# A change to a kernel

A Trainium2 kernel in Tile for eight cores. Each change is traced through the code before it is run; then its result is given, and at the end why.

## The inputs

From the reference program:

~~~python
D_MODEL = 1024
BATCH = 1
SEQ = 512
DEPTH = 1
PLE_DIM = 256
GDN_HEADS = 4
GDN_DK = 128
GDN_DV = 128
CONV_WIDTH = 4
MLSTM_HEADS = 4
MLSTM_DQK = 64
MLSTM_DV = 128
CHUNK = 64
D_FF = -(-(8 * D_MODEL) // (3 * 256)) * 256
GDN_QK = GDN_HEADS * GDN_DK
GDN_V = GDN_HEADS * GDN_DV
ML_QK = MLSTM_HEADS * MLSTM_DQK
ML_V = MLSTM_HEADS * MLSTM_DV
IN_SIZES = (GDN_QK, GDN_QK, GDN_V, GDN_V, GDN_HEADS, GDN_HEADS,
            ML_QK, ML_QK, ML_V, ML_V, MLSTM_HEADS, MLSTM_HEADS,
            D_MODEL, D_MODEL)
IN_WIDTH = 2 * GDN_QK + 2 * GDN_V + 2 * GDN_HEADS + 2 * ML_QK + 2 * ML_V + 2 * MLSTM_HEADS + 2 * D_MODEL
CONV_CH = 2 * GDN_QK + GDN_V
NORM_EPS = 1e-6
kernel_name = 'hybrid_gdn_mlstm_ple'
_drawn_inputs = setup_float32
def setup_float32(seed: int = 0) -> dict:
    key = jax.random.key(0)
    ks = jax.random.split(key, 24)
    f32 = jnp.float32
    L, D = DEPTH, D_MODEL
    def nrm(k, shape, scale):
        return jax.random.normal(k, shape, f32) * scale
    def gain(k, shape):
        return 1.0 + 0.05 * jax.random.normal(k, shape, f32)
    dt0 = jnp.exp(jax.random.uniform(ks[5], (L, GDN_HEADS), f32, np.log(1e-3), np.log(1e-1)))
    return {
        'x': jax.random.normal(ks[0], (BATCH, SEQ, D), f32),
        'p': jax.random.normal(ks[1], (DEPTH, BATCH, SEQ, PLE_DIM), f32),
        'g_mix': gain(ks[2], (L, D)),
        'w_in': nrm(ks[3], (L, D, IN_WIDTH), D ** -0.5),
        'conv_w': nrm(ks[4], (L, CONV_WIDTH, CONV_CH), CONV_WIDTH ** -0.5),
        'a_log': jnp.log(jax.random.uniform(ks[6], (L, GDN_HEADS), f32, 1.0, 16.0)),
        'dt_bias': dt0 + jnp.log(-jnp.expm1(-dt0)),
        'gdn_norm': gain(ks[7], (L, GDN_DV)),
        'ml_i_bias': nrm(ks[8], (L, MLSTM_HEADS), 0.1),
        'ml_f_bias': jnp.linspace(3.0, 6.0, MLSTM_HEADS, dtype=f32)[None, :] + nrm(ks[9], (L, MLSTM_HEADS), 0.1),
        'ml_norm': gain(ks[10], (L, MLSTM_HEADS, MLSTM_DV)),
        'w_branch_a': nrm(ks[11], (L, GDN_V, D), GDN_V ** -0.5),
        'w_branch_b': nrm(ks[12], (L, ML_V, D), ML_V ** -0.5),
        'w_out': nrm(ks[13], (L, D, D), D ** -0.5),
        'g_ffn': gain(ks[14], (L, D)),
        'w1': nrm(ks[15], (L, D, D_FF), D ** -0.5),
        'w3': nrm(ks[16], (L, D, D_FF), D ** -0.5),
        'w2': nrm(ks[17], (L, D_FF, D), D_FF ** -0.5),
        'g_ple': gain(ks[18], (L, D)),
        'w_ple_gate': nrm(ks[19], (L, D, D), D ** -0.5),
        'w_ple': nrm(ks[20], (L, PLE_DIM, D), PLE_DIM ** -0.5),
        'g_final': gain(ks[21], (D,)),
    }
def setup_float32(seed=0):
    import zlib
    import numpy as np
    out = dict(_drawn_inputs(seed))
    spreads = {}
    factors = {'gdn_norm': 3.594, 'ml_i_bias': 64.0, 'ml_norm': 3.879, 'g_ple': 25.762}
    for name, (base, spread) in spreads.items():
        noise = np.random.default_rng([zlib.crc32(name.encode()), seed]).standard_normal(out[name].shape)
        drawn = base * np.exp(spread * noise) if base else spread * noise
        out[name] = __import__('jax').numpy.asarray(drawn.astype(out[name].dtype))
    for name, factor in factors.items():
        out[name] = (out[name] * factor).astype(out[name].dtype)
    return out
def setup_inputs():
    return {k: jnp.asarray(v).astype(jnp.bfloat16) for k, v in setup_float32(0).items()}
~~~

## The kernel

This version passes the check below. Parts that the changes do not touch are left out, as marked.

~~~python
from contextlib import ExitStack
import ml_dtypes
import numpy as np
import concourse.bass as bass
from concourse import mybir
from concourse.libnrt import PhysicalAddress, get_dma_mask_from_physical, logical_to_physical_core_id
A = mybir.AluOpType
AF = mybir.ActivationFunctionType
BF = mybir.dt.bfloat16
F32 = mybir.dt.float32
HEAD = ("core_a", "core_b")
ALL = ("core_a", "core_b", "hbm")
QUAD = ("core_b", "hbm")
EPS = 1e-6
BIG = 1e30
def input_shard_spec():
    return {
        "p": (None, None, ALL, None),
        "a_log": (None, HEAD),
        "dt_bias": (None, HEAD),
        "ml_i_bias": (None, HEAD),
        "ml_f_bias": (None, HEAD),
        "ml_norm": (None, HEAD, None),
        "w1": (None, None, QUAD),
        "w3": (None, None, QUAD),
        "w2": (None, QUAD, None),
    }
def _constants():
    r = np.arange(128)
    p, f = r[:, None], r[None, :]
    one = np.ones((128, 128), np.float32)
    blocks = {"ident": (p == f) * one, "ones": one, "U": (p <= f) * one, "nU": -1.0 * (p <= f)}
    blocks["mE2"] = np.where(p >= f, 0.0, -BIG)
    blocks["mbig"] = np.where(p <= f, 0.0, BIG)
# ... lines 35 to 40 left out
    return list(blocks), np.concatenate(list(blocks.values()), axis=1).astype(ml_dtypes.bfloat16)
def kernel(tc, ins, outs):
    nc = tc.nc
    names, c_np = _constants()
    c_d = nc.inline_tensor(c_np, name="cbf")
    with (
        tc.sbuf_pool(name="sb", bufs=1) as sb,
        tc.psum_pool(name="ps", bufs=6) as pp,
        tc.psum_pool(name="pf", bufs=2) as pf,
    ):
        _body(tc, nc, ins, outs[0], sb, pp, pf, names, c_d)
def _body(tc, nc, ins, out, sb, pp, pf, cnames, c_d):
    V, S, G, T = nc.vector, nc.scalar, nc.gpsimd, nc.tensor
    cnt = [0]
    def t(shape, dt=BF, name=None):
        cnt[0] += 1
        return sb.tile(list(shape), dt, name=name or f"t{cnt[0]}")
    early, late = ExitStack(), ExitStack()
    cur = [early.enter_context(tc.sbuf_pool(name="eb", bufs=1)), early.enter_context(tc.sbuf_pool(name="we", bufs=2))]
    def e(shape, dt=BF, name=None):
        cnt[0] += 1
        return cur[0].tile(list(shape), dt, name=name or f"e{cnt[0]}")
    def w(shape, dt, name):
        return cur[1].tile(list(shape), dt, name=name)
    def ps(shape=(128, 512), dt=F32):
        cnt[0] += 1
        return pp.tile(list(shape), dt, name=f"p{cnt[0]}", tag="ps")
    def pq_(shape=(128, 512), dt=F32):
        cnt[0] += 1
        return pf.tile(list(shape), dt, name=f"f{cnt[0]}", tag="pf")
    def mm(o, l, r, start=True, stop=True):
        return T.matmul(o, l, r, start=start, stop=stop, skip_group_check=True)
    nosync = mybir.DependencyInfo(mybir.DependencyClass.NoSync, mybir.DependencyReason.DATA)
    table = [None, []]
    def after(one, *others):
        for o in others:
            if o is not None:
                tc.add_manual_dep(one.ins, o.ins.name, nosync, reason="order")
        return one
    def use_table(name):
        table[:] = [after(S.preload_act_table_set(name), table[0], *table[1]), []]
    def act(o, i, func, **kw):
        one = S.activation(o, i, func, **kw)
        if func in (AF.Exp, AF.Ln, AF.Tanh, AF.Silu):
            after(one, table[0])
            table[1].append(one)
        return one
    cpA = lambda o, i: act(o, i, AF.Copy)
    cpV = lambda o, i: V.tensor_copy(o, i)
    TT, TS, STT = V.tensor_tensor, V.tensor_scalar, V.scalar_tensor_tensor
    W = ins["w_in"][0].rearrange("(k p) n -> p k n", p=128)
    ld = nc.sync.dma_start
    ld2 = G.dma_start
    wz = t((128, 512), BF, "wz")
    V.memset(wz[:], 0.0)
    prow0 = t((8, 128), BF, "prow0")
    prow = t((12, 128), BF, "prow")
    prow2 = t((32, 128), BF, "prow2")
    V.memset(prow2[:], 0.0)
    cbf = t((128, 128 * len(cnames)), BF, "cbft")
    C = {n: cbf[:, 128 * i : 128 * i + 128] for i, n in enumerate(cnames)}
    ident, ones, U, nU = C["ident"], C["ones"], C["U"], C["nU"]
    i64 = cbf[0:64, 0:64]
    xs = [e((128, 1024), BF, f"x{i}") for i in range(4)]
    xsq = [e((128, 1024), BF, f"xsq{i}") for i in range(2)]
    wA, wB, wC, wD = [e((128, 8, 128), BF, f"w{n}") for n in "ABCD"]
    wga, wgb = [e((128, 8, 256), BF, f"w{n}") for n in ("ga", "gb")]
    wg = t((128, 8, 5), BF, "wg")
    xo = t((64, 1024), BF, "xo")
    gsc = t((128, 4), BF, "gsc")
    po = t((64, 256), BF, "po")
    wa = t((128, 4, 1024), BF, "wa")
    wb = t((128, 4, 1024), BF, "wb")
    wo = t((128, 8, 1024), BF, "wo")
    w13 = t((128, 8, 1408), BF, "w13")
    w2 = t((128, 6, 1024), BF, "w2t")
    wpl = t((128, 2, 1024), BF, "wpl")
    gfr = t((128, 512), BF, "gfr")
    cw = ins["conv_w"][0]
    rk = lambda a: a.rearrange("(k p) n -> p k n", p=128)
    r8_ = lambda a: a.rearrange("(k p) -> k p", p=128)
    S.dma_start(out=cbf[:, 0:128], in_=c_d[:, 0:128])
    S.dma_start(out=prow0[:], in_=r8_(ins["g_mix"][0]))
    for i in range(4):
        ld(out=xs[i][:], in_=ins["x"][0, 128 * i : 128 * i + 128, :])
    pid = nc.sync.partition_id()
    allpid = nc.partition_id()
    h128 = (pid // 2) * 128
    h64 = (pid // 2) * 64
    h1 = pid // 2
    odd = pid % 2
    ld(out=prow[:], in_=cw.rearrange("w (s c) -> (w s) c", c=512)[:, bass.ds(h128, 128)])
    for i, n in enumerate(("a_log", "dt_bias", "ml_i_bias", "ml_f_bias")):
        ld2(out=gsc[:, i : i + 1], in_=ins[n][0:1, 0:1].partition_broadcast(128))
    ld(out=wg[:], in_=W[:, :, bass.ds(h1 + 2048 + odd * 1544, 5)])
    ld(out=wA[:, :, 0:64], in_=W[:, :, bass.ds(h128 + 512 + odd * (1544 - h64), 64)])
    ld(out=wA[:, :, 64:128], in_=W[:, :, bass.ds(h128 + 576 + odd * (1736 - h64), 64)])
    ld(out=cbf[:, 128:], in_=c_d[:, 128:])
    ld(out=wB[:], in_=W[:, :, bass.ds(h128 + odd * 2568, 128)])
    ld(out=wC[:], in_=W[:, :, bass.ds(h128 + 1024 + odd * 2056, 128)])
    ld(out=wD[:], in_=W[:, :, bass.ds(h128 + 1536, 128)])
    ld(out=wga[:], in_=W[:, :, bass.ds(h128 * 2 + 3600, 256)])
    ld(out=wgb[:], in_=W[:, :, bass.ds(h128 * 2 + 4624, 256)])
    ld2(out=prow2[24:25, :], in_=ins["gdn_norm"][0:1, :])
    ld2(out=prow2[25:26, :], in_=ins["ml_norm"][0, 0:1, :])
    ld2(out=prow2[0:8, :], in_=r8_(ins["g_ffn"][0]))
    ld2(out=prow2[8:16, :], in_=r8_(ins["g_ple"][0]))
    for i in range(2):
        ld2(out=gfr[64 * i : 64 * i + 64], in_=ins["g_final"][512 * i : 512 * i + 512].partition_broadcast(64))
    ld(out=xo[:], in_=ins["x"][0, bass.ds(pid * 64, 64), :])
    ld(out=po[:], in_=ins["p"][0, 0])
    for a, n in ((wa, "w_branch_a"), (wb, "w_branch_b")):
        for i in range(2):
            ld(out=a[:, 2 * i : 2 * i + 2], in_=rk(ins[n][0, 256 * i : 256 * i + 256]))
    for i in range(4):
        ld(out=wo[:, 2 * i : 2 * i + 2], in_=rk(ins["w_out"][0, 256 * i : 256 * i + 256]))
    def ffn_load(k0, nk):
        ks = slice(128 * k0, 128 * k0 + 128 * nk)
        return [
            ld(out=w13[:, k0 : k0 + nk, 0:704], in_=rk(ins["w1"][0, ks])),
            ld(out=w13[:, k0 : k0 + nk, 768:1408], in_=rk(ins["w3"][0, ks, 0:640])),
        ]
    ld(out=w13[:, :, 704:768], in_=rk(ins["w3"][0, :, 640:704]))
    ffn_load(0, 2)
    ld(out=wpl[:], in_=rk(ins["w_ple"][0]))
    use_table("natural_log_exp_and_others")
    FP = ((0, 2), (2, 2), (4, 2), (6, 2))
    gsrc = t((128, 4, 512), BF, "gsrc")
    gdst = t((128, 8, 4, 64), BF, "gdst")
    zsrc = t((128, 2, 512), BF, "zsrc")
    zdst = t((128, 8, 2, 64), BF, "zdst")
    dsrc = t((1, 512), BF, "dsrc")
    ddst = t((1, 8, 64), BF, "ddst")
    osrc = t((128, 512), BF, "osrc")
    odst = t((128, 8, 64), BF, "odst")
    HP = ((0, 1), (1, 1), (2, 2), (4, 4))
    hx = [t((128, 4, n, 64), BF, f"hx{i}") for i, (_, n) in enumerate(HP)]
    rx = t((128, 4, 64), BF, "rx")
    fdst = [t((128, 3, n, 64), BF, f"fdst{i}") for i, (_, n) in enumerate(FP)]
    ydst = [t((128, 8, 256), BF, f"ydst{i}") for i in range(2)]
    dsts = [gdst, zdst, ddst, odst, *hx, rx, *fdst, *ydst]
    sl = [slice(128 * n, 128 * n + 128) for n in range(4)]
    bcc = lambda a, n: a[:, n : n + 1].to_broadcast([128, 128])
    bc4 = lambda a: a.unsqueeze(1).to_broadcast([128, 4, 128])
    v4 = lambda a: a.rearrange("p (n c) -> p n c", n=4)
    with tc.collective(replica_groups=[list(range(8))], shared_outs=[d[:] for d in dsts], sems=4 + 4 + 1 + 4 + 4) as cc:
        semi = [0]
        def send(dst, src, at=None, **kw):
            if at is None:
                at = semi[0]
                semi[0] += 1
            s = cc.sems[at]
            inc = cc.remote_dma_broadcast_einops(dst[:], src[:], remote_sem=s, **kw)
            return lambda: cc.wait_inc(s, inc, acquire=[dst[:]])
        def arms(engines):
            for arm in tc.SwitchCoreId(engines, n=256):
                rank = arm.logical % 8
                phys = [logical_to_physical_core_id(arm.logical - rank + r, arm.node_id_4) for r in range(8)]
                to = [PhysicalAddress.from_phys(p, node_id=arm.node_id_4) for p in phys]
                mask = lambda a, b: get_dma_mask_from_physical(phys[a], phys[b])
                yield rank, to, mask
        def trade(pairs):
            mine = cc.sems[semi[0] : semi[0] + len(pairs)]
            semi[0] += len(pairs)
            for rank, to, mask in arms([mybir.EngineType.Pool]):
                for (dst, src), sem in zip(pairs, mine):
                    pieces = [
                        ([bass.Src(src(s))], [bass.Dst(dst(s), rid=to[rank ^ s].rid, pnc=to[rank ^ s].pnc, write_sem=sem.sem)])
                        for s in (1, 2, 3)
                    ]
                    cc.remote_dma_fused([bass.RemoteDMATransfer(dma_engine_mask=mask(rank, rank ^ 1), pieces=pieces)])
            return [lambda dst=dst, sem=sem: cc.wait_inc(sem, 48, acquire=[dst(s) for s in (1, 2, 3)]) for (dst, _), sem in zip(pairs, mine)]
        def warm(n):
            d = pq_()
            for _ in range(n):
                mm(d[:], wz[:, 0:128], wz[:])
        warm(7)
        epsc = t((128, 1), F32, "epsc")
        V.memset(epsc[:], EPS)
        mhalf = t((128, 4), F32, "mhalf")
        V.memset(mhalf[:], -0.5)
        ss = t((128, 4), F32, "ss")
        lrs = t((128, 4), F32, "lrs")
        rs = t((128, 4), F32, "rs")
        rhl = t((128, 8), BF, "rhl")
        hT = e((128, 8, 512), BF, "hT")
        par0 = t((128, 8), F32, "par0")
        par = t((128, 12), F32, "par")
        def square(i):
            if i % 2 == 0:
                return act(xsq[0][:], xs[i][:], AF.Square, accum_out=ss[:, i : i + 1])
            else:
                return STT(xsq[1][:], xs[i][:], 1.0, xs[i][:], A.mult, A.mult, accum_out=ss[:, i : i + 1])
        pt = pq_((128, 8), BF)
        T.transpose(pt[:], prow0[:], cbf[0:8, 0:8])
        cpV(par0[:], pt[:])
        for hf in range(2):
            pts = [ps((128, 4, 256), BF) for _ in range(2)]
            for i in (2 * hf, 2 * hf + 1):
                if i < 3:
                    square(i)
                for k in range(8):
                    T.transpose(pts[k // 4][:, k % 4, 128 * (i % 2) : 128 * (i % 2) + 128], xs[i][:, 128 * k : 128 * k + 128], ident)
            for k in range(8):
                o, i_ = hT[:, k, 256 * hf : 256 * hf + 256], pts[k // 4][:, k % 4]
                if k < 4:
                    evac = TS(o, i_, par0[:, k : k + 1], None, A.mult)
                else:
                    act(o, i_, AF.Copy, scale=par0[:, k : k + 1])
        sq_ = after(square(3), evac)
        d = pq_()
        order = [None]
        def chain(one):
            order[0] = after(one, order[0])
        for _ in range(5):
            chain(mm(d[:], wz[:, 0:128], xs[3][:, 0:512]))
        pg = ps((128, 4, 5))
        pA = ps()
        prs = ps()
        def gates(ns):
            for n in ns:
                for k in range(8):
                    chain(mm(pg[:, n], hT[:, k, sl[n]], wg[:, k], k == 0, k == 7))
        def first(ks):
            for k in ks:
                chain(mm(pA[:], wA[:, k], hT[:, k], k == 0, k == 7))
        act(lrs[:], ss[:], AF.Ln, scale=1.0 / 1024, bias=epsc[:])
        TS(lrs[:], lrs[:], -0.5, None, A.mult)
        act(rs[:], lrs[:], AF.Exp)
        cpV(rhl[:, 0:4], rs[:])
        rlo = TT(rhl[:, 4:8], rs[:], rhl[:, 0:4], A.subtract)
        gates((0, 1))
        first(range(4))
        gates((2, 3))
        first((4, 5))
        for n in range(4):
            chain(mm(prs[:, sl[n]], bcc(rhl, n), ident, True, False))
            chain(mm(prs[:, sl[n]], bcc(rhl, 4 + n), ident, False, True))
        first((6, 7))
        gs32 = t((128, 4), F32, "gs32")
        after(cpV(gs32[:], gsc[:]), rlo)
        zall = t((128, 4, 5), F32, "zall")
        TT(zall[:], pg[:], rs[:].unsqueeze(2).to_broadcast([128, 4, 5]), A.mult)
        z12 = t((128, 12), F32, "z12")
        cpV(z12[:, 0:4], zall[:, :, 0])
        TS(z12[:, 4:8], zall[:, :, 4], gs32[:, 1:2], -1.0, A.add, A.mult)
        TS(z12[:, 8:12], zall[:, :, 4], gs32[:, 3:4], None, A.add)
        ea = t((128, 1), F32, "ea")
        act(ea[:], gs32[:, 0:1], AF.Exp)
        az = t((128, 12), F32, "az")
        ls = t((128, 12), F32, "ls")
        act(az[:], z12[:], AF.Abs)
        act(az[:], az[:], AF.Exp, scale=-1.0)
        rsrow = e((128, 512), F32, "rsrow")
        rsr_ = cpA(rsrow[:], prs[:])
        lnz = after(act(az[:], az[:], AF.Ln, bias=1.0), rsr_)
        TS(ls[:], z12[:], 0.0, None, A.min)
        pad1 = e((128, 515), BF, "pad1")
        G.memset(pad1[:, 0:3], 0.0)
        pad1_ = TT(pad1[:, 3:515], pA[:], rsrow[:], A.mult)
        after(TT(ls[:], ls[:], az[:], A.subtract), pad1_)
        glf = t((128, 2, 4), F32, "glf")
        TS(glf[:, 0], ls[:, 4:8], ea[:], None, A.mult)
        cpV(glf[:, 1], ls[:, 8:12])
        hl = t((128, 2, 2, 4), BF, "hl")
        cpV(hl[:, :, 0], glf[:])
        hl_ = TT(hl[:, :, 1], glf[:], hl[:, :, 0], A.subtract)
        ghl, fhl = [hl[:, i].rearrange("p a b -> p (a b)") for i in range(2)]
        use_table("exp_and_others")
        pt = pq_((128, 12), BF)
        T.transpose(pt[:], prow[:], cbf[0:12, 0:12])
        after(cpV(par[:], pt[:]), sq_)
        cwq, cwk, cwv = [par[:].rearrange("p (w s) -> p s w", s=3)[:, s] for s in range(3)]
        pools = [None, None, None]
        def a_(shape, dt=BF, name=None):
            cnt[0] += 1
            return pools[0].tile(list(shape), dt, name=name or f"a{cnt[0]}")
        def w_(shape, dt, name):
            return pools[1].tile(list(shape), dt, name=name)
        def proj(wt, o, late=0, behind=None):
            for k in range(8):
                one = mm(o[:], wt[:, k], hT[:, k], k == 0, k == 7)
                if behind is not None and k == late:
                    after(one, behind)
            return o
        def hilo(x, m):
            o = a_((128, 2 * m), BF)
            cpV(o[:, 0:m], x)
            TT(o[:, m : 2 * m], x, o[:, 0:m], A.subtract)
            return o
        par2 = t((128, 32), F32, "par2")
        def params():
            pt2 = pq_((128, 32), BF)
            one = T.transpose(pt2[:], prow2[:], cbf[0:32, 0:32])
            cpV(par2[:], pt2[:])
            return one
        recv = {}
        def share(*names):
            for n in names:
                at, dst, src, pat = {
                    "d": (0, ddst, dsrc, "R p (S t) -> S p R t"),
                    "o": (1, odst, osrc, "R p (S t) -> S p R t"),
                    "z": (2, zdst, zsrc, "R p f (S t) -> S p R f t"),
                    "g": (3, gdst, gsrc, "R p f (S t) -> S p R f t"),
                }[n]
                recv[n] = send(dst, src, at=at, rearrange=pat)
        def gdn():
            kT, qT, vT, sqk, sqq, qd, egrow, Qp = [a_((128, 512), BF, n) for n in "kT qT vT sqk sqq qd egrow Qp".split()]
            E2, ET, M2, m1, ktok, kdec, aT, BT, X, XT = [a_((128, 4, 128), BF, n) for n in "E2 ET M2 m1 ktok kdec aT BT X1 XT1".split()]
            dg = [a_((128, 4, 128), BF, f"diag{i}") for i in range(3)]
            pads = [a_((128, 515), BF, "pad0"), pad1, a_((128, 515), BF, "pad2")]
            Mb = {b: a_((128, 4, 128), BF, f"Mb{b}") for b in (2, 8, 32)}
            for i, c in ((1, cwk), (0, cwq), (2, cwv)):
                if i != 1:
                    G.memset(pads[i][:, 0:3], 0.0)
                G.tensor_tensor(dg[i][:], bc4(ident), c.unsqueeze(2).to_broadcast([128, 4, 128]), A.mult)
            G.memset(gsrc[:], 0.0)
            G.memset(zsrc[:], 0.0)
            def conv(i, c, js, behind=None):
                for j in js:
                    one = after(mm(c[:], dg[i][:, j], pads[i][:, j : j + 512], j == 0, j == 3), behind)
                return one
            def silu2(c, dst):
                th = w_((128, 512), BF, "th")
                act(th[:], c[:], AF.Tanh, scale=0.5)
                STT(dst[:], th[:], 1.0, c[:], A.add, A.mult)
# ... lines 367 to 424 left out
            for n in range(4):
                STT(M2[:, n], pkk[:, sl[n]], rb[:, n : n + 1], E2[:, n], A.mult, A.mult)
            TT(m1[:], M2[:], bc4(C["l1"]), A.mult)
            pX = ps((128, 512), BF)
            for n in range(4):
                tr_ = T.transpose(pX[:, sl[n]], m1[:, n], ident)
            for one in pv_mm[2:]:
                after(one, tr_)
            TT(Mb[2][:], M2[:], bc4(C["l2"]), A.mult)
            x_ = TT(X[:], v4(pX[:]), bc4(ident), A.add)
            x1_ = after(TT(XT[:], m1[:], bc4(ident), A.add), x_)
            for b in (8, 32):
                G.tensor_tensor(Mb[b][:], M2[:], bc4(C[f"l{b}"]), A.mult)
            after(TT(ksc[:], rb[:], egc, A.mult), x1_)
            after(STT(vsc[:], rk_[:], 0.5, beta[:], A.mult, A.mult), x1_)
            G.tensor_tensor(kdec[:], ktok[:], colb(kde), A.mult)
            G.tensor_tensor(rhs[:, :, 128:256], ktok[:], colb(ksc[:]), A.mult)
            vraw = a_((128, 512), F32, "vraw")
            cpA(vraw[:], pv[:])
            G.tensor_tensor(pads[2][:, 3:515], vraw[:], rsrow[:], A.mult)
            def some(b, hop):
                if (b, hop) == (2, 1):
                    after(TT(pads[0][:, 3:515], pq[:], rsrow[:], A.mult), gate_[1])
                elif (b, hop) == (2, 2):
                    cq[0] = pq_()
                    conv(0, cq[0], (0, 1), rec[0])
                elif (b, hop) == (2, 3):
                    conv(0, cq[0], (2, 3), rec[0])
                    silu2(cq[0], qT)
                elif (b, hop) == (8, 1):
                    G.tensor_tensor(sqq[:], qT[:], qT[:], A.mult)
                    G.tensor_tensor(qd[:], qT[:], egrow[:], A.mult)
                    cq[1] = pq_()
                    conv(2, cq[1], (0, 1), rec[0])
                elif (b, hop) == (8, 2):
                    conv(2, cq[1], (2, 3), rec[0])
                    silu2(cq[1], vT)
                elif (b, hop) == (8, 3):
                    ptv = pq_((128, 4, 128), BF)
                    for n in range(4):
                        after(T.transpose(ptv[:, n], vT[:, sl[n]], ident), rec[0])
                    vtok = a_((128, 4, 128), BF, "vtok")
                    cpA(vtok[:], ptv[:])
                    G.tensor_tensor(rhs[:, :, 0:128], vtok[:], colb(vsc[:]), A.mult)
                elif (b, hop) == (32, 1):
                    pkq = pq_()
                    for n in range(4):
                        after(mm(pkq[:, sl[n]], kT[:, sl[n]], qT[:, sl[n]]), rec[0])
                    kq = a_((128, 4, 128), BF, "kq")
                    cpA(kq[:], v4(pkq[:]))
                    G.tensor_tensor(aT[:], kq[:], ET[:], A.mult)
                elif (b, hop) == (32, 2):
                    psq = pq_((1, 512))
                    after(mm(psq[:], ones[:, 0:1], sqq[:]), rec[0])
                    TS(dsrc[:], psq[:], 4 * EPS, None, A.add)
                    after(params(), rec[0])
            cq, rec = [None, None], [None]
            def mi(*a):
                rec[0] = mm(*a)
                return rec[0]
# ... lines 485 to 487 left out
            for b in (2, 8, 32):
# ... lines 489 to 527 left out
                X, XT = X2, XT2
# ... lines 529 to 564 left out
        def mlstm():
# ... lines 566 to 591 left out
            Md = a_((128, 4, 128), F32, "Md")
            TT(Md[:], v4(Mr[:]), bc4(C["mbig"]), A.add)
            pbr = ps((1, 512))
            for n in range(4):
                mm(pbr[:, sl[n]], bhl[:, n : n + 1], ident, True, False)
                mm(pbr[:, sl[n]], bhl[:, 4 + n : 5 + n], ident, False, True)
            mrow = a_((1, 512), F32, "mrow")
            TT(mrow[:], pbr[:], Mr[0:1, :], A.add)
            act(mrow[:], mrow[:], AF.Exp, scale=-1.0)
            for i, wt in enumerate((wD, wC)):
                hg = a_((128, 1), F32)
                TS(hg[:], par2[:, 24 + i : 25 + i], 0.5, None, A.mult)
                pz = proj(wt, ps())
                zs = w_((128, 512), F32, "gp")
                TT(zs[:], pz[:], rsrow[:], A.mult)
                thz = w_((128, 512), BF, "thz")
                act(thz[:], zs[:], AF.Tanh, scale=0.5)
                if i == 0:
                    TS(thz[:], thz[:], 1.0, hg[:], A.add, A.mult)
                    TT(zsrc[:, 0], thz[:], zs[:], A.mult)
                else:
                    TS(zsrc[:, 1], thz[:], 1.0, hg[:], A.add, A.mult)
            vF = a_((128, 512), BF, "vF")
            TT(vF[:], pB[:], rsrow[:], A.mult)
            pv = ps((128, 4, 128), BF)
            for n in range(4):
                T.transpose(pv[:, n], vF[:, sl[n]], ident)
            vt = a_((128, 4, 128), BF, "vt")
            cpA(vt[:], pv[:])
            Pt = []
            for i in range(4):
                n = 512 - 128 * i
                Ex = w_((128, 512), BF, "Ex")
                act(Ex[:, 0:128], Md[:, i], AF.Exp, scale=-1.0, bias=acx[:, i : i + 1])
                if n > 128:
                    act(Ex[:, 128:n], Mr[:, 128 * i + 128 :], AF.Exp, scale=-1.0, bias=acx[:, i : i + 1])
                psx = pq_()
                mm(psx[:, 0:n], mkT[:, sl[i]], mqT[:, 128 * i :])
                Pi = a_((128, n), BF, f"Pi{i}")
                TT(Pi[:], psx[:, 0:n], Ex[:, 0:n], A.mult)
                Pt.append(Pi)
            pden = ps((1, 512))
            for i in range(4):
                mm(pden[:, 128 * i :], ones[:, 0:1], Pt[i][:], i == 0, i == 3)
            pnum = ps()
            for i in range(4):
                mm(pnum[:, 128 * i :], vt[:, i], Pt[i][:], i == 0, i == 3)
            cpA(osrc[:], pnum[:])
            nden = a_((1, 512), F32, "nden")
            act(nden[:], pden[:], AF.Abs)
            TT(nden[:], nden[:], mrow[:], A.max)
            TT(dsrc[:], nden[:], nden[:], A.mult)
            share(*"doz")
            for i in range(4):
                pga = proj((wga, wgb)[i // 2][:, :, 128 * (i % 2) : 128 * (i % 2) + 128], ps())
                gp = w_((128, 512), F32, "gp")
                for c in (slice(0, 256), slice(256, 512)):
                    TT(gp[:, c], pga[:, c], rsrow[:, c], A.mult)
                    act(gsrc[:, i, c], gp[:, c], AF.Tanh, scale=0.5)
            share("g")
        keep = list(table[1]), table[0]
        semi[0] = 4
        def arm(body):
            table[:] = [keep[1], list(keep[0])]
            with tc.sbuf_pool(name=body.__name__, bufs=1) as p0, tc.sbuf_pool(name=body.__name__ + "w", bufs=2) as p1:
                pools[:] = [p0, p1, None]
                body()
        with tc.If(allpid % 2 == 0) as branch:
            arm(gdn)
        with branch.Else():
            arm(mlstm)
        pxo = pq_((128, 8, 64), BF)
        for k in range(8):
            T.transpose(pxo[:, k], xo[:, 128 * k : 128 * k + 128], i64)
        xoT = t((128, 8, 64), BF, "xoT")
        cpV(xoT[:], pxo[:])
        ppo = pq_((128, 2, 64), BF)
        for k in range(2):
            T.transpose(ppo[:, k], po[:, 128 * k : 128 * k + 128], i64)
# ... lines 671 to 676 left out
        for _ in range(9):
            warm_ = mm(d[:, 0:128], wz[:, 0:128], osrc[:, 0:128])
        pair = t((128, 128), F32, "pair")
        for i in range(2):
            TT(pair[:, 64 * i : 64 * i + 64], ident[:, 0:64], ident[:, 64:128], A.add)
        g_ffn, g_ple = par2[:, 0:8], par2[:, 8:16]
        recv["z"]()
        recv["d"]()
# ... lines 685 to 687 left out
        wpg = e((128, 8, 1024), BF, "wpg")
        fsrc = [e((128, 3, n, 64), BF, f"fsrc{i}") for i, (_, n) in enumerate(FP)]
        ysrc = [e((128, 256), BF, f"ysrc{i}") for i in range(2)]
        dv = ddst[:].rearrange("p (h j) t -> p h j t", j=2)
        sqo = e((128, 8, 64), BF, "sqo")
        sqo_ = after(TT(sqo[:], odst[:], odst[:], A.mult), poT_)
        sync = mybir.DependencyInfo(mybir.DependencyClass.Sync, mybir.DependencyReason.DATA)
        def behind(load, other):
            tc.add_manual_dep(load.ins, other.ins.name, sync, reason="behind an exchange")
        for one in ffn_load(2, 2) + ffn_load(4, 2):
            behind(one, sqo_)
        pso = ps((128, 8, 64))
        pj = pso[:].rearrange("p (h j) t -> p h j t", j=2)
        after(mm(pj[:, :, 0], C["epsgd"][0:1], dv[:, :, 0], True, False), warm_)
        after(mm(pj[:, :, 1], C["epsml"][0:1], dv[:, :, 1], False, False), warm_)
        pso_ = mm(pso[:], ones, sqo[:], False, True)
        ppw = ps()
        for k in range(2):
            for hf in range(2):
                after(mm(ppw[64 * hf : 64 * hf + 64], poT[:, k], wpl[:, k, 512 * hf : 512 * hf + 512], k == 0, k == 1), pso_)
        pwh = t((128, 512), BF, "pwh")
        rso = e((128, 8, 64), F32, "rso")
# ... lines 710 to 713 left out
        on = e((128, 8, 64), BF, "on")
# ... lines 715 to 719 left out
        for hf in range(2):
# ... lines 721 to 730 left out
        for hf in range(2):
# ... lines 732 to 747 left out
        part = [0, 1, 2, 2, 3, 3, 3, 3]
        pxf = lambda f: px2[part[f]][:, f - HP[part[f]][0]]
        def out_first(fs):
            for f in fs:
                for k in range(4):
                    mm(pxf(f), wo[:, k, 128 * f : 128 * f + 128], mx[0][:, k], k == 0 and f in (0, 1, 2, 4), False)
# ... lines 754 to 768 left out
        for one in ffn_load(6, 2):
            behind(one, hsrc_)
        def rstd(sq):
            pn = ps((128, 64))
            for k in range(8):
                mm(pn[:], ones, sq[:, k], k == 0, k == 7)
            l = w((128, 64), F32, "lnr")
            act(l[:], pn[:], AF.Ln, scale=1.0 / 1024, bias=epsc[:])
            return l
        hact = e((128, 6, 256), BF, "hact")
        GR = ((0, 5), (1, 2), (3, 4))
        accs = [[al((128, 2, 256)) for _ in range(2)] for al in (pq_, ps, ps)]
        def cols(i, c, k):
            c0 = 128 * c + (0, 768)[i]
            return w13[:, k, c0 : c0 + 128]
        def up(g, i, q, s0=0, s1=4):
            k0, nk = HP[q]
            for n, c in enumerate(GR[g]):
                if c == 5 and i == 1:
                    continue
                for k in range(k0, k0 + nk):
                    mm(accs[g][i][:, n, 64 * s0 : 64 * s1], cols(i, c, k), hx[q][:, s0:s1, k - k0, :], k == n == s0 == 0, k == 7)
        def up_all(q, *slots):
            for g in range(3):
                for i in range(2):
                    up(g, i, q, *slots)
# ... lines 795 to 844 left out
        order = [None]
        def chain(one):
            order[0] = after(one, order[0])
        def norm3(ks):
            for k in ks:
                for hf in range(2):
                    chain(mm(pn3[64 * hf : 64 * hf + 64], sq3[:, k], ones[:, 0:1], k == 0, k == 7))
        def gate(ks):
            for k in ks:
                for hf in range(2):
                    chain(mm(pgt[64 * hf : 64 * hf + 64], h3[:, k], wpg[:, k, 512 * hf : 512 * hf + 512], k == 0, k == 7))
# ... lines 856 to 876 left out
        def contract(f, js):
            for j in js:
                p0 = 64 * (f // 2 % 2) if down[j] == 5 else 0
                p1 = p0 + 64 if down[j] == 5 else 128
                mm(pout[f // 2][:, f % 2], w2[p0:p1, down[j], 128 * f : 128 * f + 128], hact[p0:p1, down[j]], j == 0 and f % 2 == 0, False)
# ... lines 882 to 885 left out
        recv_f, part = [], []
# ... lines 887 to 943 left out
        for rank, to, mask in arms([mybir.EngineType.Pool, mybir.EngineType.SP]):
            for i in range(2):
                cc.remote_dma(ydst[i][:, rank], ysrc[i][:], remote_sem=ysem[i], pid=to[0].pnc, routing_id=to[0].rid, dma_engine_mask=mask(rank, 0))
            if rank == 0:
                for i in range(2):
                    cc.wait_inc(ysem[i], sum(bin(mask(r, 0)).count("1") for r in range(8)), acquire=[ydst[i][:]])
                    for hf in range(2):
                        c0 = 512 * hf + 256 * i
# ... lines 952 to 954 left out
~~~

## The check

Each version is built for the chip and then run in the instruction-level simulator with its race detector on. The run must end, and the outputs must be finite and agree with the reference within bounds. A version can fail by a data race, a semaphore race, a deadlock, NaN or inf, wrong values, a read of memory that it has not written, or a refusal by the build. The simulator fills memory that was never written with NaN and refuses most reads of bytes that still belong to an earlier tile. Tile gives a tile its slot at its first write; tiles of one tag take their slots in the order in which the code first writes them, while other ready work may be reordered; a deadlock over slots is found when the kernel is built.

## Change 1, to the kernel above

~~~diff
--- before.py
+++ after.py
@@ -15,6 +15,7 @@
 BIG = 1e30
 def input_shard_spec():
     return {
+        "x": (None, ALL, None),
         "p": (None, None, ALL, None),
         "a_log": (None, HEAD),
         "dt_bias": (None, HEAD),
@@ -101,8 +102,8 @@
     C = {n: cbf[:, 128 * i : 128 * i + 128] for i, n in enumerate(cnames)}
     ident, ones, U, nU = C["ident"], C["ones"], C["U"], C["nU"]
     i64 = cbf[0:64, 0:64]
-    xs = [e((128, 1024), BF, f"x{i}") for i in range(4)]
-    xsq = [e((128, 1024), BF, f"xsq{i}") for i in range(2)]
+    xsq = e((64, 1024), BF, "xsq")
+    hT = t((128, 8, 512), BF, "hT")
     wA, wB, wC, wD = [e((128, 8, 128), BF, f"w{n}") for n in "ABCD"]
     wga, wgb = [e((128, 8, 256), BF, f"w{n}") for n in ("ga", "gb")]
     wg = t((128, 8, 5), BF, "wg")
@@ -119,50 +120,50 @@
     cw = ins["conv_w"][0]
     rk = lambda a: a.rearrange("(k p) n -> p k n", p=128)
     r8_ = lambda a: a.rearrange("(k p) -> k p", p=128)
-    S.dma_start(out=cbf[:, 0:128], in_=c_d[:, 0:128])
-    S.dma_start(out=prow0[:], in_=r8_(ins["g_mix"][0]))
-    for i in range(4):
-        ld(out=xs[i][:], in_=ins["x"][0, 128 * i : 128 * i + 128, :])
+    ld(out=xo[:], in_=ins["x"][0])
+    ld(out=cbf[:, 0:128], in_=c_d[:, 0:128])
+    ld(out=prow0[:], in_=r8_(ins["g_mix"][0]))
     pid = nc.sync.partition_id()
     allpid = nc.partition_id()
     h128 = (pid // 2) * 128
     h64 = (pid // 2) * 64
     h1 = pid // 2
     odd = pid % 2
-    ld(out=prow[:], in_=cw.rearrange("w (s c) -> (w s) c", c=512)[:, bass.ds(h128, 128)])
-    for i, n in enumerate(("a_log", "dt_bias", "ml_i_bias", "ml_f_bias")):
-        ld2(out=gsc[:, i : i + 1], in_=ins[n][0:1, 0:1].partition_broadcast(128))
-    ld(out=wg[:], in_=W[:, :, bass.ds(h1 + 2048 + odd * 1544, 5)])
     ld(out=wA[:, :, 0:64], in_=W[:, :, bass.ds(h128 + 512 + odd * (1544 - h64), 64)])
     ld(out=wA[:, :, 64:128], in_=W[:, :, bass.ds(h128 + 576 + odd * (1736 - h64), 64)])
-    ld(out=cbf[:, 128:], in_=c_d[:, 128:])
-    ld(out=wB[:], in_=W[:, :, bass.ds(h128 + odd * 2568, 128)])
-    ld(out=wC[:], in_=W[:, :, bass.ds(h128 + 1024 + odd * 2056, 128)])
-    ld(out=wD[:], in_=W[:, :, bass.ds(h128 + 1536, 128)])
-    ld(out=wga[:], in_=W[:, :, bass.ds(h128 * 2 + 3600, 256)])
-    ld(out=wgb[:], in_=W[:, :, bass.ds(h128 * 2 + 4624, 256)])
-    ld2(out=prow2[24:25, :], in_=ins["gdn_norm"][0:1, :])
-    ld2(out=prow2[25:26, :], in_=ins["ml_norm"][0, 0:1, :])
-    ld2(out=prow2[0:8, :], in_=r8_(ins["g_ffn"][0]))
-    ld2(out=prow2[8:16, :], in_=r8_(ins["g_ple"][0]))
-    for i in range(2):
-        ld2(out=gfr[64 * i : 64 * i + 64], in_=ins["g_final"][512 * i : 512 * i + 512].partition_broadcast(64))
-    ld(out=xo[:], in_=ins["x"][0, bass.ds(pid * 64, 64), :])
-    ld(out=po[:], in_=ins["p"][0, 0])
-    for a, n in ((wa, "w_branch_a"), (wb, "w_branch_b")):
-        for i in range(2):
-            ld(out=a[:, 2 * i : 2 * i + 2], in_=rk(ins[n][0, 256 * i : 256 * i + 256]))
-    for i in range(4):
-        ld(out=wo[:, 2 * i : 2 * i + 2], in_=rk(ins["w_out"][0, 256 * i : 256 * i + 256]))
+    ld(out=wg[:], in_=W[:, :, bass.ds(h1 + 2048 + odd * 1544, 5)])
+    for i, n in enumerate(("a_log", "dt_bias", "ml_i_bias", "ml_f_bias")):
+        S.dma_start(out=gsc[:, i : i + 1], in_=ins[n][0:1, 0:1].partition_broadcast(128))
+    ld(out=prow[:], in_=cw.rearrange("w (s c) -> (w s) c", c=512)[:, bass.ds(h128, 128)])
     def ffn_load(k0, nk):
         ks = slice(128 * k0, 128 * k0 + 128 * nk)
         return [
             ld(out=w13[:, k0 : k0 + nk, 0:704], in_=rk(ins["w1"][0, ks])),
             ld(out=w13[:, k0 : k0 + nk, 768:1408], in_=rk(ins["w3"][0, ks, 0:640])),
         ]
-    ld(out=w13[:, :, 704:768], in_=rk(ins["w3"][0, :, 640:704]))
-    ffn_load(0, 2)
-    ld(out=wpl[:], in_=rk(ins["w_ple"][0]))
+    def more_loads():
+        one = ld(out=wB[:], in_=W[:, :, bass.ds(h128 + odd * 2568, 128)])
+        ld(out=cbf[:, 128:], in_=c_d[:, 128:])
+        ld(out=wC[:], in_=W[:, :, bass.ds(h128 + 1024 + odd * 2056, 128)])
+        ld(out=wD[:], in_=W[:, :, bass.ds(h128 + 1536, 128)])
+        ld(out=wga[:], in_=W[:, :, bass.ds(h128 * 2 + 3600, 256)])
+        ld(out=wgb[:], in_=W[:, :, bass.ds(h128 * 2 + 4624, 256)])
+        ld(out=prow2[24:25, :], in_=ins["gdn_norm"][0:1, :])
+        ld(out=prow2[25:26, :], in_=ins["ml_norm"][0, 0:1, :])
+        ld(out=prow2[0:8, :], in_=r8_(ins["g_ffn"][0]))
+        ld(out=prow2[8:16, :], in_=r8_(ins["g_ple"][0]))
+        for i in range(2):
+            ld(out=gfr[64 * i : 64 * i + 64], in_=ins["g_final"][512 * i : 512 * i + 512].partition_broadcast(64))
+        ld(out=po[:], in_=ins["p"][0, 0])
+        for a, n in ((wa, "w_branch_a"), (wb, "w_branch_b")):
+            for i in range(2):
+                ld(out=a[:, 2 * i : 2 * i + 2], in_=rk(ins[n][0, 256 * i : 256 * i + 256]))
+        for i in range(4):
+            ld(out=wo[:, 2 * i : 2 * i + 2], in_=rk(ins["w_out"][0, 256 * i : 256 * i + 256]))
+        ld(out=w13[:, :, 704:768], in_=rk(ins["w3"][0, :, 640:704]))
+        ffn_load(0, 2)
+        ld(out=wpl[:], in_=rk(ins["w_ple"][0]))
+        return one
     use_table("natural_log_exp_and_others")
     FP = ((0, 2), (2, 2), (4, 2), (6, 2))
     gsrc = t((128, 4, 512), BF, "gsrc")
@@ -178,12 +179,12 @@
     rx = t((128, 4, 64), BF, "rx")
     fdst = [t((128, 3, n, 64), BF, f"fdst{i}") for i, (_, n) in enumerate(FP)]
     ydst = [t((128, 8, 256), BF, f"ydst{i}") for i in range(2)]
-    dsts = [gdst, zdst, ddst, odst, *hx, rx, *fdst, *ydst]
+    dsts = [hT, gdst, zdst, ddst, odst, *hx, rx, *fdst, *ydst]
     sl = [slice(128 * n, 128 * n + 128) for n in range(4)]
     bcc = lambda a, n: a[:, n : n + 1].to_broadcast([128, 128])
     bc4 = lambda a: a.unsqueeze(1).to_broadcast([128, 4, 128])
     v4 = lambda a: a.rearrange("p (n c) -> p n c", n=4)
-    with tc.collective(replica_groups=[list(range(8))], shared_outs=[d[:] for d in dsts], sems=4 + 4 + 1 + 4 + 4) as cc:
+    with tc.collective(replica_groups=[list(range(8))], shared_outs=[d[:] for d in dsts], sems=4 + 4 + 1 + 4 + 4 + 4) as cc:
         semi = [0]
         def send(dst, src, at=None, **kw):
             if at is None:
@@ -214,73 +215,70 @@
             d = pq_()
             for _ in range(n):
                 mm(d[:], wz[:, 0:128], wz[:])
-        warm(7)
+        sync = mybir.DependencyInfo(mybir.DependencyClass.Sync, mybir.DependencyReason.DATA)
+        def behind(load, other):
+            tc.add_manual_dep(load.ins, other.ins.name, sync, reason="behind an exchange")
+        warm(6)
         epsc = t((128, 1), F32, "epsc")
         V.memset(epsc[:], EPS)
         mhalf = t((128, 4), F32, "mhalf")
         V.memset(mhalf[:], -0.5)
-        ss = t((128, 4), F32, "ss")
-        lrs = t((128, 4), F32, "lrs")
-        rs = t((128, 4), F32, "rs")
-        rhl = t((128, 8), BF, "rhl")
-        hT = e((128, 8, 512), BF, "hT")
+        ss = t((64, 2), F32, "ss")
+        rs = t((64, 1), F32, "rs")
+        dh = t((64, 64), BF, "dh")
+        dl = t((64, 64), BF, "dl")
         par0 = t((128, 8), F32, "par0")
         par = t((128, 12), F32, "par")
-        def square(i):
-            if i % 2 == 0:
-                return act(xsq[0][:], xs[i][:], AF.Square, accum_out=ss[:, i : i + 1])
-            else:
-                return STT(xsq[1][:], xs[i][:], 1.0, xs[i][:], A.mult, A.mult, accum_out=ss[:, i : i + 1])
+        hown = t((128, 8, 64), BF, "hown")
+        STT(xsq[:, 0:512], xo[:, 0:512], 1.0, xo[:, 0:512], A.mult, A.mult, accum_out=ss[:, 0:1])
+        act(xsq[:, 512:1024], xo[:, 512:1024], AF.Square, accum_out=ss[:, 1:2])
+        TT(rs[:], ss[:, 0:1], ss[:, 1:2], A.add)
+        act(rs[:], rs[:], AF.Ln, scale=1.0 / 1024, bias=epsc[0:64])
+        act(rs[:], rs[:], AF.Exp, scale=-0.5)
         pt = pq_((128, 8), BF)
         T.transpose(pt[:], prow0[:], cbf[0:8, 0:8])
         cpV(par0[:], pt[:])
-        for hf in range(2):
-            pts = [ps((128, 4, 256), BF) for _ in range(2)]
-            for i in (2 * hf, 2 * hf + 1):
-                if i < 3:
-                    square(i)
-                for k in range(8):
-                    T.transpose(pts[k // 4][:, k % 4, 128 * (i % 2) : 128 * (i % 2) + 128], xs[i][:, 128 * k : 128 * k + 128], ident)
-            for k in range(8):
-                o, i_ = hT[:, k, 256 * hf : 256 * hf + 256], pts[k // 4][:, k % 4]
-                if k < 4:
-                    evac = TS(o, i_, par0[:, k : k + 1], None, A.mult)
-                else:
-                    act(o, i_, AF.Copy, scale=par0[:, k : k + 1])
-        sq_ = after(square(3), evac)
-        d = pq_()
+        TS(dh[:], i64, rs[:], None, A.mult)
+        STT(dl[:], i64, rs[:], dh[:], A.mult, A.subtract)
         order = [None]
         def chain(one):
             order[0] = after(one, order[0])
-        for _ in range(5):
-            chain(mm(d[:], wz[:, 0:128], xs[3][:, 0:512]))
+        recv_x = []
+        for q in range(4):
+            px = ps((128, 2, 64))
+            for i in range(2):
+                k = 2 * q + i
+                for part in (dh, dl):
+                    chain(mm(px[:, i], xo[:, 128 * k : 128 * k + 128], part[:], i == 0 and part is dh, part is dl))
+            sc_ = TT(hown[:, 2 * q : 2 * q + 2], px[:], par0[:, 2 * q : 2 * q + 2].unsqueeze(2).to_broadcast([128, 2, 64]), A.mult)
+            sem = cc.sems[semi[0]]
+            semi[0] += 1
+            inc = 0
+            for k in (2 * q, 2 * q + 1):
+                inc += cc.remote_dma_broadcast_einops(hT[:, k].rearrange("p (r t) -> p r t", r=8), hown[:, k], remote_sem=sem, repeat="R p t -> S p R t")
+            recv_x.append((sem, inc, hT[:, 2 * q : 2 * q + 2]))
+        behind(more_loads(), sc_)
+        d = pq_()
+        for _ in range(4):
+            chain(mm(d[:], wz[:, 0:128], wz[:]))
         pg = ps((128, 4, 5))
-        pA = ps()
-        prs = ps()
-        def gates(ns):
-            for n in ns:
-                for k in range(8):
-                    chain(mm(pg[:, n], hT[:, k, sl[n]], wg[:, k], k == 0, k == 7))
-        def first(ks):
-            for k in ks:
-                chain(mm(pA[:], wA[:, k], hT[:, k], k == 0, k == 7))
-        act(lrs[:], ss[:], AF.Ln, scale=1.0 / 1024, bias=epsc[:])
-        TS(lrs[:], lrs[:], -0.5, None, A.mult)
-        act(rs[:], lrs[:], AF.Exp)
-        cpV(rhl[:, 0:4], rs[:])
-        rlo = TT(rhl[:, 4:8], rs[:], rhl[:, 0:4], A.subtract)
-        gates((0, 1))
-        first(range(4))
-        gates((2, 3))
-        first((4, 5))
-        for n in range(4):
-            chain(mm(prs[:, sl[n]], bcc(rhl, n), ident, True, False))
-            chain(mm(prs[:, sl[n]], bcc(rhl, 4 + n), ident, False, True))
-        first((6, 7))
+        pA = [ps((128, 256)) for _ in range(2)]
+        for q, (sem, inc, dst) in enumerate(recv_x):
+            cc.wait_inc(sem, inc, acquire=[dst])
+            for k in (2 * q, 2 * q + 1):
+                for i in range(2):
+                    chain(mm(pA[i][:], wA[:, k], hT[:, k, 256 * i : 256 * i + 256], k == 0, k == 7))
+            for k in (2 * q, 2 * q + 1):
+                for n in range(4):
+                    chain(mm(pg[:, n], hT[:, k, sl[n]], wg[:, k], k == n == 0, k == 7))
         gs32 = t((128, 4), F32, "gs32")
-        after(cpV(gs32[:], gsc[:]), rlo)
+        cpV(gs32[:], gsc[:])
         zall = t((128, 4, 5), F32, "zall")
-        TT(zall[:], pg[:], rs[:].unsqueeze(2).to_broadcast([128, 4, 5]), A.mult)
+        pad1 = e((128, 515), BF, "pad1")
+        G.memset(pad1[:, 0:3], 0.0)
+        pad1_ = cpV(pad1[:, 3:259], pA[0][:])
+        pad1a = cpA(pad1[:, 259:515], pA[1][:])
+        after(cpV(zall[:], pg[:]), pad1_)
         z12 = t((128, 12), F32, "z12")
         cpV(z12[:, 0:4], zall[:, :, 0])
         TS(z12[:, 4:8], zall[:, :, 4], gs32[:, 1:2], -1.0, A.add, A.mult)
@@ -289,16 +287,11 @@
         act(ea[:], gs32[:, 0:1], AF.Exp)
         az = t((128, 12), F32, "az")
         ls = t((128, 12), F32, "ls")
-        act(az[:], z12[:], AF.Abs)
+        after(act(az[:], z12[:], AF.Abs), pad1a)
         act(az[:], az[:], AF.Exp, scale=-1.0)
-        rsrow = e((128, 512), F32, "rsrow")
-        rsr_ = cpA(rsrow[:], prs[:])
-        lnz = after(act(az[:], az[:], AF.Ln, bias=1.0), rsr_)
+        act(az[:], az[:], AF.Ln, bias=1.0)
         TS(ls[:], z12[:], 0.0, None, A.min)
-        pad1 = e((128, 515), BF, "pad1")
-        G.memset(pad1[:, 0:3], 0.0)
-        pad1_ = TT(pad1[:, 3:515], pA[:], rsrow[:], A.mult)
-        after(TT(ls[:], ls[:], az[:], A.subtract), pad1_)
+        TT(ls[:], ls[:], az[:], A.subtract)
         glf = t((128, 2, 4), F32, "glf")
         TS(glf[:, 0], ls[:, 4:8], ea[:], None, A.mult)
         cpV(glf[:, 1], ls[:, 8:12])
@@ -309,7 +302,7 @@
         use_table("exp_and_others")
         pt = pq_((128, 12), BF)
         T.transpose(pt[:], prow[:], cbf[0:12, 0:12])
-        after(cpV(par[:], pt[:]), sq_)
+        cpV(par[:], pt[:])
         cwq, cwk, cwv = [par[:].rearrange("p (w s) -> p s w", s=3)[:, s] for s in range(3)]
         pools = [None, None, None]
         def a_(shape, dt=BF, name=None):
@@ -338,10 +331,10 @@
         def share(*names):
             for n in names:
                 at, dst, src, pat = {
-                    "d": (0, ddst, dsrc, "R p (S t) -> S p R t"),
-                    "o": (1, odst, osrc, "R p (S t) -> S p R t"),
-                    "z": (2, zdst, zsrc, "R p f (S t) -> S p R f t"),
-                    "g": (3, gdst, gsrc, "R p f (S t) -> S p R f t"),
+                    "d": (4, ddst, dsrc, "R p (S t) -> S p R t"),
+                    "o": (5, odst, osrc, "R p (S t) -> S p R t"),
+                    "z": (6, zdst, zsrc, "R p f (S t) -> S p R f t"),
+                    "g": (7, gdst, gsrc, "R p f (S t) -> S p R f t"),
                 }[n]
                 recv[n] = send(dst, src, at=at, rearrange=pat)
         def gdn():
@@ -439,12 +432,10 @@
             after(STT(vsc[:], rk_[:], 0.5, beta[:], A.mult, A.mult), x1_)
             G.tensor_tensor(kdec[:], ktok[:], colb(kde), A.mult)
             G.tensor_tensor(rhs[:, :, 128:256], ktok[:], colb(ksc[:]), A.mult)
-            vraw = a_((128, 512), F32, "vraw")
-            cpA(vraw[:], pv[:])
-            G.tensor_tensor(pads[2][:, 3:515], vraw[:], rsrow[:], A.mult)
+            cpA(pads[2][:, 3:515], pv[:])
             def some(b, hop):
                 if (b, hop) == (2, 1):
-                    after(TT(pads[0][:, 3:515], pq[:], rsrow[:], A.mult), gate_[1])
+                    after(cpV(pads[0][:, 3:515], pq[:]), gate_[1])
                 elif (b, hop) == (2, 2):
                     cq[0] = pq_()
                     conv(0, cq[0], (0, 1), rec[0])
@@ -602,17 +593,15 @@
                 hg = a_((128, 1), F32)
                 TS(hg[:], par2[:, 24 + i : 25 + i], 0.5, None, A.mult)
                 pz = proj(wt, ps())
-                zs = w_((128, 512), F32, "gp")
-                TT(zs[:], pz[:], rsrow[:], A.mult)
                 thz = w_((128, 512), BF, "thz")
-                act(thz[:], zs[:], AF.Tanh, scale=0.5)
+                act(thz[:], pz[:], AF.Tanh, scale=0.5)
                 if i == 0:
                     TS(thz[:], thz[:], 1.0, hg[:], A.add, A.mult)
-                    TT(zsrc[:, 0], thz[:], zs[:], A.mult)
+                    TT(zsrc[:, 0], thz[:], pz[:], A.mult)
                 else:
                     TS(zsrc[:, 1], thz[:], 1.0, hg[:], A.add, A.mult)
             vF = a_((128, 512), BF, "vF")
-            TT(vF[:], pB[:], rsrow[:], A.mult)
+            cpV(vF[:], pB[:])
             pv = ps((128, 4, 128), BF)
             for n in range(4):
                 T.transpose(pv[:, n], vF[:, sl[n]], ident)
@@ -644,13 +633,9 @@
             share(*"doz")
             for i in range(4):
                 pga = proj((wga, wgb)[i // 2][:, :, 128 * (i % 2) : 128 * (i % 2) + 128], ps())
-                gp = w_((128, 512), F32, "gp")
-                for c in (slice(0, 256), slice(256, 512)):
-                    TT(gp[:, c], pga[:, c], rsrow[:, c], A.mult)
-                    act(gsrc[:, i, c], gp[:, c], AF.Tanh, scale=0.5)
+                act(gsrc[:, i], pga[:], AF.Tanh, scale=0.5)
             share("g")
         keep = list(table[1]), table[0]
-        semi[0] = 4
         def arm(body):
             table[:] = [keep[1], list(keep[0])]
             with tc.sbuf_pool(name=body.__name__, bufs=1) as p0, tc.sbuf_pool(name=body.__name__ + "w", bufs=2) as p1:
@@ -691,9 +676,6 @@
         dv = ddst[:].rearrange("p (h j) t -> p h j t", j=2)
         sqo = e((128, 8, 64), BF, "sqo")
         sqo_ = after(TT(sqo[:], odst[:], odst[:], A.mult), poT_)
-        sync = mybir.DependencyInfo(mybir.DependencyClass.Sync, mybir.DependencyReason.DATA)
-        def behind(load, other):
-            tc.add_manual_dep(load.ins, other.ins.name, sync, reason="behind an exchange")
         for one in ffn_load(2, 2) + ffn_load(4, 2):
             behind(one, sqo_)
         pso = ps((128, 8, 64))
~~~

### Trace

1. The hunks, in order.
   - `x` becomes sharded over `ALL`, so each core holds 64 rows.
   - `xs` goes. `xsq` is [64,1024]. `hT` moves to the `sb` pool.
   - Loads are reordered, and the later ones move into `more_loads()`.
   - `dsts` gains `hT`, and `sems` goes from 17 to 21.
   - The front end computes `rs` for the core's own 64 rows, forms `hown` in `px` (tag `ps`), and broadcasts it into `hT` on four semaphores taken through `semi`. Then come `pA` (two tiles) and `pg`.
   - `rsrow`, `prs` and `rhl` go, with plain copies instead of products.
   - `share` moves from indices 0..3 to 4..7.
   - The `rsrow` products go in gdn and mlstm.
   - `semi[0] = 4` is deleted before `def arm`.
   - `sync` and `behind` move earlier.

2. Is the sharded load in shape? `ALL` splits 512 rows eight ways, so `ins["x"][0]` is [64,1024], the shape of `xo`. It is written by its DMA before the squares and matmuls read it. `i64` lies in `cbf[:, 0:128]`, which is loaded early. `prow0` is loaded before its transpose. This holds.

3. Is the norm computed correctly? `STT(xsq[:, 0:512], ..., accum_out=ss[:, 0:1])` and the `Square` into `ss[:, 1:2]` cover 1024 columns. `TT(rs...)` adds the halves; `Ln` with scale 1/1024 and `epsc[0:64]`, then `Exp` with scale -0.5, give the reciprocal root. `dh` is the bf16 diagonal and `dl` its remainder `i64*rs - dh`. Operands are [64,64] with a [64,1] fp32 scalar, all at partition 0. The matmul `xo[:, 128k:128k+128]` against `part` gives [128,64], the scaled transpose. Values agree.

4. Do the `px` accumulation flags hold? Within one bank the order by `chain` is i=0 dh (start), i=0 dl, i=1 dh, i=1 dl. The only start clears the bits of the bank. For i=1, dh finds its columns clear and overwrites, then dl adds. The Trainium skill's PSUM page describes exactly this idiom: first_mm once per bank, with disjoint columns. The reader `TT(hown..., px, par0...)` has one PSUM input. Closed.

5. Do `pg` and `pA` hold? `pA[0]` and `pA[1]` are separate tiles, each with start at k=0 and stop at k=7. For `pg`, `k == n == 0` is true only at k=0, n=0, first by `chain`; n=1..3 at k=0 write clear columns, and k=1..7 add. Slots of tag `ps`: px0..px3, pA0, pA1, pg make seven first writes over six slots. The seventh takes a slot freed by a `sc_` that depends on nothing later, so no cycle forms. `pf` sees the warm tile, `pt`, `d`, `pt` over two slots, each ended by its own last access. Closed.

6. Is `hT` received before it is read? For q=0, two broadcasts (k=0,1) add to `inc` on `cc.sems[0]`; q=3 uses `cc.sems[3]` for k=6,7. `wait_inc(sem, inc, acquire=[dst])` precedes the matmuls on the same chunks. Each rank writes its own 64 columns of `hT[:, k]` through `(r t)`. After the four trips `semi[0]` is 4.

7. Do moved loads still precede their readers? `behind(more_loads(), sc_)` ties only the `wB` load to `sc_`; `sc_` needs none of the moved loads. The rest write `cbf[:, 128:]`, `wC`, `prow2`, `w13` and others before readers that come later in the code, and Tile tracks those reads. `prow2` is still memset first. Closed.

8. Do the removed `rsrow` products leave undefined names or wrong scale? `hT` is already scaled by `rs`, so `pz`, `pB`, `pga` and `pv` need no factor. `TT(zsrc[:, 0], thz[:], pz[:])` has one PSUM input and an SBUF output. `pad1[:, 3:259]` and `[259:515]` cover 512 columns, and the memset covers 0..2. Whether the left-out parts of gdn and mlstm name `rsrow`, or `pA` as a tile, cannot be seen.

9. Which semaphores does the later traffic take? Formerly `share` used indices 0..3 by `at=`, which does not move `semi`, and `semi[0] = 4` put the next exchange after them. Now `share` uses `"d": (4`, `"o": (5`, `"z": (6`, `"g": (7`, again through `at=`. The line `at = semi[0]; semi[0] += 1` runs only when `at is None`. So after both arms `semi[0]` is still 4 from step 6, and the assignment that could have moved it is deleted, not raised to 8.

10. What does the next exchange get? `trade` takes `cc.sems[semi[0] : semi[0] + len(pairs)]`, so the first later allocation starts at index 4, which is d's semaphore; four allocations fill 4, 5, 6 and 7. The count agrees: 21 is the old 17 plus four, the old plan used 4 for `share` and left 13 after, and starting at 4 the 13 end at 16, leaving at least 17..20 idle. The callers of `trade` and of later sends are left out, but those unchanged lines followed `semi[0] = 4` in the passing code and worked from it.

11. Can the shared indices actually meet? Take core Y waiting at `recv["d"]()` on sem 4 for the pieces of d. Core X can have received everything it needs and run on to its post-merge exchange, because X's receipt of Z's d says nothing about Y's receipt of it. X's writes then raise sem 4 on Y while Z's d piece is still on its way. The total reaches Y's target with a d piece missing. Nothing printed makes X wait for Y's receipt before the later exchange. The same holds for sems 5..7 with o, z and g. The Trainium skill's DMA page warns of this arithmetic for two DMAs sharing one semaphore: the later one's completions fill the earlier wait's count.

12. Does a cumulative or absolute `wait_inc` rescue it? If targets accumulate, the mix of step 11 remains. If they do not, a later wait of 48 on the same index can be met by d's increments. In either reading one wait can be satisfied by different increments.

13. Weighing: the norm, the PSUM groups, the slots and the reordered loads close. The fault that stands is semaphore indices 4..7 serving two exchanges, possible from the code structure alone and visible to a race detector without unlucky timing. Stale values or NaN would only be consequences of it. The forecast is a semaphore race between the `share` exchanges and the first exchange after the arms.

Verdict before the run: it fails with a semaphore race (chance of passing: 5 in 100).

### Result

The version failed with a semaphore race.

~~~text
concourse.bass_interp.WorkerRaceCondition: Worker process crashed during simulation: 1 (exit code 1), 2 (exit code 1), 3 (exit code 1), 4 (exit code 1), 5 (exit code 1), 6 (exit code 1), 8 (exit code 1)
Worker 1 raised bass_rust.SemaphoreRace: core 1 (I-1264) increments semaphore 105:collective_4_88 from 16 to 32 and is ordered neither after PE (I-8976)'s wait for it >= 16 nor after core 0 (I-786) (incremented it to 2), core 3 (I-942) (incremented it to 4), core 5 (I-942) (incremented it to 6), core 1 (I-942) (incremented it to 8), core 2 (I-786) (incremented it to 10), core 7 (I-942) (incremented it to 12), core 4 (I-786) (incremented it to 14), core 6 (I-786) (incremented it to 16), which that wait counted: on hardware it may land first and be what that wait saw instead.
(The other workers' errors are in this exception's `raised`, and on stderr.)
~~~

## Trying a fix

Steps 9 to 11 found it. Semaphore `collective_4_88` got 16 from eight cores' d broadcasts, which PE (I-8976) counted, then 16 more from core 1 (I-1264), likely a `trade` piece. Later allocations must begin at 8; restoring the deleted assignment with that value separates all four.

~~~diff
--- before.py
+++ after.py
@@ -637,4 +637,5 @@
             share("g")
         keep = list(table[1]), table[0]
+        semi[0] = 8
         def arm(body):
             table[:] = [keep[1], list(keep[0])]
~~~

The x broadcasts keep 0 to 3, `share` keeps 4 to 7, and later exchanges take 8 to 18, so no later increment reaches d, o, z or g. The 13 indices that the old plan left for them fit exactly in 21. The build already passed, so missing names and space are settled. What remains is a fault in the new front end or tail that the race stopped the run from showing; that risk is small. Chance of passing: 88 in 100.

The patched version passed the check.

The passing run confirms that moving the counter to 8 ends the race. It also bears out, in the simulator and not on a chip, the forecast that the new front end and the tail hid no second fault. The patch cures the fault: it separates the semaphores, adds no order, and gives up no part of the change. That a `trade` piece made the second increment rests on left-out callers; the try calls it only likely.

## Why change 1 failed

The rule comes from the message: another core's increment that a `>=` wait did not count must be ordered after that wait or after the increments that it counted. Before the change, `semi[0] = 4` kept the counter past the explicit indices 0 to 3 of `share`, so no later exchange could add to their counts and no such order was needed.

On a chip, not run, no wrong result is shown, and the later exchange follows much work on received data, which makes harm unlikely but does not exclude it.

The trace in hindsight. The forecast was right, and by the true cause. Steps 9 to 11 decided it.

Two steps are loose. Step 11 has core Y "waiting at `recv["d"]()`"; that call only declares the count, and what waits is this core's first later access to `ddst`. Step 12 says "a later wait of 48 on the same index can be met by d's increments". The `d` push brings 16, so at least two pieces of 16 must join it; `d` alone cannot meet 48.

Step 10's count of the 13 indices that the old plan left holds. Steps 9 and 10 rested on left-out callers of `trade`; the failing run and the passing one, which differ only in where the counter stands, bear out the reuse. Steps 4, 5 and 8 are borne out by the patched version, which has the same lines and passed in the simulator.

To carry over. When a change adds counter-drawn semaphores ahead of exchanges with fixed indices, recompute where the counter stands afterwards, especially if an assignment to the counter is deleted. Check that no drawn index meets a fixed one, unless the later increments are ordered after the earlier wait or after the increments that it counted.
